# A change to a kernel

A Trainium2 kernel in raw Bass. Each change is traced through the code before it is run; then its result is given, and at the end why.

## The inputs

From the reference program:

~~~python
D_MODEL = 1024
BATCH = 1
SEQ = 1024
DEPTH = 1
SSM_WIDTH = D_MODEL // 2
SSM_GROUP = 16
SSM_GROUPS = SSM_WIDTH // SSM_GROUP
SSM_STATE = 64
SSM_CHUNK_MAX = 512
DT_MIN = 1e-3
DT_MAX = 1e-1
ATTN_HEADS = 8
HEAD_DIM = 64
ATTN_WIDTH = ATTN_HEADS * HEAD_DIM
IDX_HEADS = 8
IDX_DIM = 64
IDX_SCALE = (IDX_HEADS * IDX_DIM) ** -0.5
TOPK_MAX = 256
Q_BLOCK = 128
RMS_EPS = 1e-6
IN_WIDTHS = (
    SSM_WIDTH,
    SSM_WIDTH,
    ATTN_WIDTH,
    HEAD_DIM,
    HEAD_DIM,
    ATTN_WIDTH,
    IDX_HEADS * IDX_DIM,
    IDX_DIM,
    IDX_HEADS,
    D_MODEL,
    D_MODEL,
)
IN_COLS = sum(IN_WIDTHS)
IN_SPLITS = tuple(int(s) for s in np.cumsum(IN_WIDTHS)[:-1])
D_MIX = 2 * D_MODEL
D_ATT = D_MIX // 2
ATT_HEAD_DIM = 64
ATT_HEADS = D_ATT // ATT_HEAD_DIM
ATT_STEPS = 128
DILATIONS = (1, 4, 16)
D_SSM = D_MIX - D_ATT
SSM_HEAD_DIM = 64
SSM_HEADS = D_SSM // SSM_HEAD_DIM
SSM_GROUPS_2 = 2
SSM_STATE_2 = 128
CONV_WIDTH = 4
CHUNK = 128
NORM_EPS = 1e-5
def setup_inputs(seed=0):
    out = dict(first_inputs(seed))
    for name, value in second_inputs(seed + 1).items():
        if name != "x":
            out[name + "_2"] = value
    return out
def setup_inputs(seed=0):
    import zlib
    import numpy as np
    out = dict(_drawn_inputs(seed))
    spreads = {}
    factors = {'norm_g': 8.0,
     'b_mod': 8.0,
     'a_re': 64.0,
     'a_im': 64.0,
     'b_re': 64.0,
     'b_im': 64.0,
     'c_re': 64.0,
     'c_im': 64.0,
     'log_dt': 64.0,
     'b_glu': 50.274,
     'conv_b_2': 3.46,
     'ln_b_2': 2.676}
    for name, (base, spread) in spreads.items():
        noise = np.random.default_rng([zlib.crc32(name.encode()), seed]).standard_normal(out[name].shape)
        drawn = base * np.exp(spread * noise) if base else spread * noise
        out[name] = __import__('jax').numpy.asarray(drawn.astype(out[name].dtype))
    for name, factor in factors.items():
        out[name] = (out[name] * factor).astype(out[name].dtype)
    return out
~~~

## The kernel

This version passes the check below. Parts that the changes do not touch are left out, as marked.

~~~python
from contextlib import ExitStack
import numpy as np
import concourse.bass as bass
from concourse import mybir
F32 = mybir.dt.float32
BF16 = mybir.dt.bfloat16
ALU = mybir.AluOpType
ACT = mybir.ActivationFunctionType
AX_X = mybir.AxisListType.X
P = 128
SEQ = 1024
D = 1024
KD = D // P
NT = SEQ // P
# ... lines 15 to 19 left out
SUB = 4
# ... lines 21 to 23 left out
DH = 64
TOPK = 256
IDX_SCALE = 512.0 ** -0.5
# ... lines 27 to 31 left out
RUN = P // RES
FAR = 7 * RUN
WINDOW = FAR + 2 * P
CHUNK = 128
CONV_TILES = 12
# ... lines 37 to 63 left out
def weight_plan():
    loads = ["small", "qi", "q", "xa", "za", "ga0", "ga1", "gb0", "glu",
             "zb", "ao", "gb1", "gate0", "gate1", "bo", "out0", "out1", "xbc0", "xbc1", "xbc2", "zs0", "zs1"]
    loads += ["pair0", "woS0", "woS1"] + [f"pair{j}" for j in range(1, 8)] + ["woA0", "woA1"]
    return loads
# ... lines 69 to 75 stand in the diff
    for j in range(8):
        count[f"pair{j}"] = len(PAIR_UNITS)
    units, first = [], {}
    for name in LOADS:
        first[name] = len(units)
# ... lines 81 to 85 left out
    a = first["xbc1"]
    first = {name: u + 3 * (u >= a) for name, u in first.items()}
    first["dt"] = a
    units[a:a] = [("dt", i) for i in range(3)]
    a = first["xbc2"]
# ... lines 91 to 99 stand in the diff
SPLIT_LOADS = [n for n in LOADS if n not in WHOLE]
LOW, HIGH = 0, 1
PRODUCTS = ((LOW, HIGH), (HIGH, LOW), (HIGH, HIGH))
# ... lines 103 to 126 left out
def layer_kernel(nc, x, mods, loads, params, consts, rows, alibi, out, x2_dram, gates_dram, q_dram, sums_dram):
    ctx = ExitStack()
    with ctx:
        def sb(name, shape):
            return ctx.enter_context(nc.sbuf_tensor(name, shape, F32))
        def sem(name):
            return ctx.enter_context(nc.semaphore(name))
        W = sb("W", [P, 2, LOADW])
        hT = sb("hT", [P, KD, SEQ])
        arena = sb("arena", [P, 31744])
# ... lines 137 to 139 left out
        ps = ctx.enter_context(nc.psum_tensor("ps", [P, 8, BANK], F32))
        def area(a, n, pattern=None, **k):
            v = arena[:, a:a + n]
            return v.rearrange(pattern, **k) if pattern else v
        def par(name):
            return pk[:, PARAMS[name]]
# ... lines 146 to 163 left out
        ident, tri, ones = con("ident"), con("tri"), con("ones")
# ... lines 165 to 202 left out
        Z = area(0, 8192, "p (t d) -> p t d", t=NT)
        xs = area(8192, 8192, "p (t d) -> p t d", t=NT)
        mixS = area(8192, 8192, "p (f t) -> p f t", f=KD)
        BTf = area(16384, 2048, "p (g t) -> p g t", g=2)
        CTf = area(18432, 2048, "p (g t) -> p g t", g=2)
        Btok = area(20480, 2048, "p (t g n) -> p t g n", t=NT, g=2)
        raw = [area(22528 + 1028 * s, 1028) for s in range(2)]
        acc = [area(24584 + 1024 * s, 1024) for s in range(2)]
        cxs = [area(26632 + 1024 * s, 1024) for s in range(2)]
        decay = [area(22528 + 1024 * s, 1024, "p (h l) -> p h l", h=8) for s in range(2)]
# ... lines 213 to 223 stand in the diff
        squared = area(28288, 512)
        TB = [area(28672 + 512 * x, WINDOW) for x in range(2)]
        dist, nlog = (pk[:, PARAMS["br"].start + WINDOW * n:PARAMS["br"].start + WINDOW * (n + 1)] for n in range(2))
        res = area(0, 8192, "p (t d) -> p t d", t=NT)
# ... lines 228 to 238 left out
        ssp = little(64)
# ... lines 240 to 257 left out
        dtr, dtv, adt, cst, ecs, dte, ctot = (small_junk[:, 128 * q:128 * q + 128] for q in range(7))
# ... lines 259 to 270 left out
        s_free = sem("unit_evacuated")
# ... lines 272 to 326 left out
        s_back = [sem(f"{n}_gate_back") for n in ("first", "second")]
        s_ht2 = sem("second_hT_written")
        s_dtv = sem("dt_vector")
        s_dtw = sem("dt_weights_kept")
        s_dta = sem("dt_scalar")
        s_conv = sem("channels_convolved")
        s_silu = sem("channels_activated")
        s_ct = sem("channels_transposed")
        s_xs = sem("channels_placed")
# ... lines 336 to 349 stand in the diff
                  ("att", ("squares", "mean", "root", "inverse")))}
        s_alibi = sem("alibi_loaded")
        s_ln = [sem(f"layernorm_{w}") for w in ("var", "root", "row")]
        s_out = sem("output_stored")
        s_att = [{w: sem(f"att1_{w}") for w in ("scores", "biased", "exp", "inverse", "scaled", "transposed", "copied",
                                                "weighted", "read")},
                 {w: sem(f"att2_{w}") for w in ("scores", "biased", "exp", "inverse", "scaled", "transposed", "copied",
                                                "weighted", "read")}]
        block = ctx.enter_context(nc.Block())
        def unit_end(name):
            return max(u for u, (load, _) in enumerate(UNITS) if load == name) + 1
# ... lines 361 to 366 stand in the diff
            q = u - FIRST["ga0"]
            return q % 2, q // 2
        def sc_at(i):
# ... lines 370 to 412 left out
        def _(sp):
            def load(n):
                if n >= 2:
                    sp.wait_ge(s_unit, unit_end(LOADS[n - 2]))
                    if n == 2:
                        sp.wait_ge(s_dtw, 1)
                else:
# ... lines 420 to 428 stand in the diff
            nc.sync.dma_start(XR0[:, 4:8, :], x[512:1024].rearrange("(t p) d -> p t d", p=P)).then_inc(s_x[1], 16)
            nc.sync.dma_start(ck[:, 0:256], consts[:, 0:256]).then_inc(s_con, 16)
            for m in range(4):
# ... lines 432 to 435 left out
            for n in range(1, len(LOADS)):
                load(n)
                name = LOADS[n - 1]
                if name == "xbc2":
                    sp.wait_ge(s_cume, 1)
                    nc.sync.dma_start(sums_dram, sumsT).then_inc(s_sums, 16)
                    sp.wait_ge(s_sums, 16)
# ... lines 443 to 449 stand in the diff
                        sp.wait_ge(s_free, FIRST["q"] + i + 1)
                        at_ = (i // 2) * SEQ + (i % 2) * 512
                        nc.sync.dma_start(q_dram[:, at_:at_ + 512], q_stage[i % 2]).then_inc(s_qst[i % 2], 16)
                if name == "zb":
                    for slot in range(2):
                        sp.wait_ge(s_qst[slot], 16 * 4)
                    nc.sync.dma_start(qT1.rearrange("p f t -> p (f t)"), q_dram).then_inc(s_qback, 16)
                if name in SPILLED:
                    for u in range(FIRST[name], unit_end(name)):
                        slot, _ = spill_slot(u)
                        at_ = (4 * int(name[2]) + UNITS[u][1] // 2) * SEQ + (UNITS[u][1] % 2) * 512
                        sp.wait_ge(s_free, u + 1)
                        nc.sync.dma_start(gates_dram[int(name[1] == "b"), :, at_:at_ + 512], stage[slot])\
                            .then_inc(s_spill[slot], 16)
            for t in range(NT):
                sp.wait_ge(s_ln[2], t + 1)
                nc.sync.dma_start(out[t * P:(t + 1) * P, :], res[:, t, :]).then_inc(s_out, 16)
            sp.wait_ge(s_out, 16 * NT)
        @block.gpsimd
        def _(pool):
            chain = [0]
            def link(ins):
                chain[0] += 1
                ins.then_inc(s_g, 1)
                pool.wait_ge(s_g, chain[0])
            def mult(o, a, b):
                return nc.gpsimd.tensor_tensor(o, a, b, ALU.mult)
# ... lines 477 to 517 left out
            def turns(b):
# ... lines 519 to 525 left out
                nc.gpsimd.tensor_tensor(sinT, cosT, sinT, ALU.subtract).then_inc(s_turn, 1)
                pool.wait_ge(s_turn, b + 1)
            def gelu_low(b):
                pool.wait_ge(s_ya, b + 1)
                v = yaT[:, b, :]
                nc.gpsimd.tensor_tensor(low(v), v, high(v), ALU.subtract).then_inc(s_yalow, 1)
# ... lines 532 to 547 left out
            for c in range(8):
# ... lines 549 to 551 left out
                pool.wait_ge(s_free, FIRST["glu"] + 2 * c + 2)
                link(mult(a, a, za))
                link(mult(za, a, s))
                nc.gpsimd.tensor_tensor(low(za), za, high(za), ALU.subtract).then_inc(s_comb, 1)
# ... lines 556 to 558 left out
            for i in range(16):
                if i == 4:
                    split("gb1")
                pool.wait_ge(s_free, FIRST["ao"] + i + 1)
# ... lines 563 to 565 left out
            def gated_low(m):
                i, j = items1[m][2:]
                pool.wait_ge(s_att[0]["read"], m + 1)
                v = ybT[:, j, i * P:(i + 1) * P]
                nc.gpsimd.tensor_tensor(low(v), v, high(v), ALU.subtract).then_inc(s_yblow, 1)
# ... lines 571 to 586 left out
            for i in range(16):
                pool.wait_ge(s_free, FIRST["bo"] + i + 1)
# ... lines 589 to 597 left out
            for i in range(16):
                name, t = OUT_ORDER[i]
                pool.wait_ge(s_free, FIRST["out0"] + i + 1)
# ... lines 601 to 607 left out
            nc.gpsimd.dma_start(nlog, alibi[1]).then_inc(s_alibi, 16)
            for t in range(NT):
                pool.wait_ge(s_x2, t + 1)
# ... lines 611 to 622 stand in the diff
            split("pair1")
            def pair_done(j):
                if j:
# ... lines 626 to 629 left out
                for half in range(2):
                    pool.wait_ge(s_yg, 2 * j + half + 1)
                    v = mixA[:, j, half * 512:half * 512 + 512]
                    nc.gpsimd.tensor_tensor(low(v), v, high(v), ALU.subtract).then_inc(s_alow, 1)
# ... lines 634 to 636 left out
            for j in range(8):
                if j >= 1:
                    pair_done(j - 1)
                if j == 7:
                    pool.wait_ge(s_unit, unit_end("pair7"))
                    pool.wait_ge(s_x2st, 16 * NT)
# ... lines 643 to 653 left out
        def _(pe):
            mm = nc.tensor.matmul
            def operands(name, i):
# ... lines 657 to 683 left out
                if name in ("out0", "out1", "zs0", "zs1"):
                    src = mT if name[0] == "o" else hT
# ... lines 686 to 690 left out
                if name[:2] == "wo":
                    src = mixS if name[2] == "S" else mixA
                    return KD, [(full, lambda k: acts(src, k, i * P, P), lambda k: weights(KD, k, 0, 512))]
                return KD, [(full, lambda k: weights(KD, k, (i // 2) * P, P), lambda k: acts(hT, k, half, 512))]
            def unit(u, share=None):
# ... lines 696 to 704 left out
                if before is not None and share != 1:
                    pe.wait_ge(s_free, before + 1)
                if name == "small" and i >= 4:
                    pe.wait_ge(s_free, FIRST["small"] + 2)
# ... lines 709 to 714 left out
                if name == "sums":
                    pe.wait_ge(s_con2, 16)
                    pe.wait_ge(s_dtv, 3)
                    mm(ps[:, unit_bank(u), 0:128], tri, adt, start=True, stop=True)
                    mm(ps[:, unit_bank(u), 128:256], ones, adt, start=True, stop=True)
                    mm(ps[:, unit_bank(u), 256:384], adt, tri, start=True, stop=True).then_inc(s_unit, 1)
                    return
                if name == "dt" and i == 2:
                    pe.wait_ge(s_free, FIRST["dt"] + 2)
# ... lines 724 to 736 left out
                for (cols, lhs, rhs), span in spans:
                    for k in span:
# ... lines 739 to 745 left out
                        for a, b in PRODUCTS:
                            last = mm(o, left[:, :, a], right[:, :, b], start=(k == 0 and (a, b) == PRODUCTS[0]),
                                      stop=(k == steps - 1 and (a, b) == PRODUCTS[-1]))
                if share != 0:
                    last.then_inc(s_unit, 1)
# ... lines 751 to 769 stand in the diff
                def weigh(m, g, b0, nb):
                    i = items[m][2]
                    pe.wait_ge(sems["copied"], 2 * g + 2)
                    if b0 == 0 and m >= 1:
                        pe.wait_ge(sems["read"], m)
# ... lines 775 to 815 left out
            def window_attention(sems, items, filler):
                def scores(n):
                    j, i = items[n][3], items[n][2]
                    if i == 0:
                        pe.wait_ge(s_free, FIRST[f"pair{j}"] + 4)
# ... lines 821 to 827 left out
                    if far:
                        for r in range(RES):
                            for x in range(2):
                                at_ = i * P + RUN * r
# ... lines 832 to 835 left out
                def turn(m):
                    i, g = items[m][2], item_group[m]
                    far, near = far_keys(i), min(i + 1, 2)
                    for x in range(2):
# ... lines 840 to 843 left out
                        for back in range(near):
                            b = near_place(i, back)
                            at_ = far + (near - 1 - back) * P
# ... lines 847 to 867 left out
                def weigh(m):
# ... lines 869 to 871 left out
                        pe.wait_ge(sems["read"], m // 2)
# ... lines 873 to 882 left out
                    for c in range(0, far_turned(i), P):
                        n = min(P, far_turned(i) - c)
                        for r in range(RES):
                            for x in range(2):
                                at_ = 2 * P + c + RUN * r
# ... lines 888 to 953 left out
            pe.wait_ge(s_free, unit_end("xa"))
# ... lines 955 to 997 left out
            pe.wait_ge(s_free, unit_end("ao"))
# ... lines 999 to 1008 left out
            pe.wait_ge(s_att[0]["read"], 32)
# ... lines 1010 to 1032 left out
            unit(FIRST["xbc0"])
            unit(FIRST["xbc0"] + 1)
            turn_x2(range(8, 16))
# ... lines 1036 to 1048 stand in the diff
                if ct == 4:
                    units("dt")
                if ct == 8:
                    units("sums")
# ... lines 1053 to 1095 stand in the diff
            def next_pair(n, place):
                j, i = n // 8 + 1, n % 8
                if j < 8 and n < 64:
                    u = FIRST[f"pair{j}"]
                    unit(u + i, place)
            pe.wait_ge(s_free, unit_end("woS1"))
            window_attention(s_att[1], items2, next_pair)
            pe.wait_ge(s_att[1]["read"], 32)
# ... lines 1104 to 1110 left out
            last.then_inc(s_nrm["att"][0], 1)
# ... lines 1112 to 1117 left out
        def _(act):
            A = nc.scalar.activation
            chain = [0]
            def link(ins):
                chain[0] += 1
                ins.then_inc(s_a, 1)
                act.wait_ge(s_a, chain[0])
            def evac(u):
# ... lines 1126 to 1140 left out
                elif name == "xa":
# ... lines 1142 to 1148 left out
                    last.then_inc(s_free, 2)
# ... lines 1150 to 1222 left out
            def pair_attention(sems, items, tiles, width, extra):
                for n in range(len(items)):
                    keys = width(items[n][2])
                    for x in range(2):
                        act.wait_ge(sems["biased"], 2 * n + x + 1)
                        t = tiles["rows"][n % 2][x][:, 0:keys]
                        A(t, t, ACT.Exp, bias=mneg4[:, (n % 2) * 2 + x:(n % 2) * 2 + x + 1], scale=-1.0,
                          accum_out=den[:, (n % 2) * 2 + x:(n % 2) * 2 + x + 1]).then_inc(sems["exp"], 1)
# ... lines 1231 to 1239 left out
            for half in range(2):
# ... lines 1241 to 1243 left out
                for t in range(4):
                    last = A(square_junk[t], XR0[:, 4 * half + t, :], ACT.Square,
                             accum_out=ss[:, 4 * half + t:4 * half + t + 1])
# ... lines 1247 to 1270 left out
            for n in range(6 * HEADS1):
# ... lines 1272 to 1276 left out
                A(relu_sl[n % 2][:, 0:keys], ps[:, b:b + 2, :].rearrange("p a b -> p (a b)")[:, 0:keys], ACT.Relu,
                  scale=IDX_SCALE).then_inc(s_ixr, 1)
# ... lines 1279 to 1281 left out
            for b in range(4):
# ... lines 1283 to 1285 left out
                A(sinT, sinT, ACT.Sin, scale=SIN_SCALE).then_inc(s_trig, 1)
# ... lines 1287 to 1298 left out
                for j in range(4):
                    for s in range(SUB):
                        dst = yaT[32 * j:32 * j + 32, b, :].rearrange("p (c s) -> p s c", s=SUB)[:, s, :]
# ... lines 1302 to 1320 left out
            def x2_norm(t):
# ... lines 1322 to 1324 left out
                A(x2_junk[t % 2], XR[:, t, :], ACT.Square, accum_out=ss[:, t:t + 1]).then_inc(s_x2n[0], 1)
# ... lines 1326 to 1345 left out
            evac(FIRST["xbc0"] + 3)
            def steps():
                evacs("dt")
                act.wait_ge(s_dtv, 1)
# ... lines 1350 to 1361 stand in the diff
                if ct == 8:
                    evacs("sums")
                    act.wait_ge(s_dtv, 4)
                    A(dte, dte, ACT.Exp).then_inc(s_cume, 1)
                if ct >= 2:
                    for half in range(2):
# ... lines 1368 to 1402 stand in the diff
                j, i = n // 8 + 1, n % 8
                if j < 8:
                    u = FIRST[f"pair{j}"]
                    if place == 1:
# ... lines 1407 to 1411 left out
            act.wait_ge(s_nrm["att"][1], 1)
            A(rs, rs, ACT.Sqrt).then_inc(s_nrm["att"][2], 1)
# ... lines 1414 to 1417 left out
        def _(dve):
            chain = [0]
            V = nc.vector
            def link(ins):
                chain[0] += 1
                ins.then_inc(s_v, 1)
                dve.wait_ge(s_v, chain[0])
            def mult(o, a, b):
                return V.tensor_tensor(o, a, b, ALU.mult)
            def pair_attention(sems, items, groups, tiles, bias_of, close):
# ... lines 1428 to 1433 left out
                def closing(m):
                    dve.wait_ge(sems["weighted"], products(groups, m))
                    close(m, ps[:, 1, 0:P]).then_inc(sems["read"], 1)
# ... lines 1437 to 1459 left out
            def window_attention(sems, items, bias_of, close, extra):
# ... lines 1461 to 1476 left out
                def v_copies(n):
                    (j, what), g = V_TURNS[n], v_group[n]
                    for c in range(2):
# ... lines 1480 to 1484 left out
                        else:
                            V.tensor_copy(pair_vT[j % 2][:, c * 512:c * 512 + 512], ps[:, 6 + c, :]).then_inc(sems["copied"], 1)
                for n in range(len(items) + 2):
                    if n < len(items):
# ... lines 1489 to 1492 left out
                        for x in range(2):
                            at_ = (n % 2) * 2 + x
# ... lines 1495 to 1501 left out
                        close(n - 3, ps[:, 1, 0:2 * P]).then_inc(sems["read"], 1)
# ... lines 1503 to 1619 left out
            def counts(levels):
                for b, i in enumerate(COUNTED):
                    last = V.tensor_scalar(junk[b], sc_at(i), levels[b], None, ALU.is_ge, ALU.add,
                                           accum_out=count3[:, b:b + 1])
                    if b == 0:
                        chain[0] += 1
                        last.then_inc(s_v, 1)
                        first = chain[0]
# ... lines 1628 to 1751 left out
            dve.wait_ge(s_free, unit_end("zb"))
# ... lines 1753 to 1757 left out
            def split_out(name):
# ... lines 1759 to 1762 left out
                V.tensor_tensor(low(w), w, high(w), ALU.subtract).then_inc(s_pack, 1)
            split_out("out0")
            for i in range(16):
                dve.wait_ge(s_comb, 25 + i)
                m = mT[:, i % 8, (i // 8) * 512:(i // 8) * 512 + 512]
                V.tensor_tensor(low(m), m, high(m), ALU.subtract).then_inc(s_mlow, 1)
            dve.wait_ge(s_free, unit_end("gate1"))
# ... lines 1770 to 1782 left out
            def x2_low(some):
                for n in some:
# ... lines 1785 to 1787 left out
                    V.tensor_tensor(low(v), ps[:, 4 + n % 4, :], high(v), ALU.subtract).then_inc(s_ht2, 1)
# ... lines 1789 to 1798 left out
            def steps():
                dve.wait_ge(s_free, FIRST["dt"] + 3)
                link(V.tensor_tensor(by_chunk(dtr), by_chunk(dtr), par("dtb").unsqueeze(1).to_broadcast([P, NT, 16]),
                                     ALU.add))
                link(V.tensor_scalar(dtv, dtr, -1.0, None, ALU.mult))
                V.tensor_tensor(dtv, dtv, dtr, ALU.max).then_inc(s_dtv, 1)
                dve.wait_ge(s_dta, 1)
# ... lines 1806 to 1815 stand in the diff
                    steps()
                if ct == 8:
                    dve.wait_ge(s_cume, 1)
                    V.tensor_tensor(dte, dte, cst, ALU.subtract).then_inc(s_dtv, 1)
                dve.wait_ge(s_free, conv_ready(ct))
                if ct >= 2:
                    dve.wait_ge(s_silu, ct - 1)
                a = acc[ct % 2]
                link(V.tensor_scalar(a, raw[ct % 2][:, 0:1024], par("convw")[:, 4 * ct:4 * ct + 1], None, ALU.mult))
                for w in range(1, 4):
                    ins = V.scalar_tensor_tensor(a, raw[ct % 2][:, w:w + 1024],
                                                 par("convw")[:, 4 * ct + w:4 * ct + w + 1], a, ALU.mult, ALU.add)
                    if w < 3:
# ... lines 1829 to 1873 stand in the diff
                dve.wait_ge(s_gated, m + 1)
            def pair_gate_made(j, h):
                u = FIRST[f"pair{j}"] + PAIR_UNITS.index(("z", h))
                dve.wait_ge(s_tanh, 2 * j + h + 1)
                v = pair_gate(j)[:, h * 512:h * 512 + 512]
                V.scalar_tensor_tensor(v, v, 1.0, ps[:, unit_bank(u), :], ALU.add, ALU.mult).then_inc(s_free, 1)
# ... lines 1880 to 1883 left out
            dve.wait_ge(s_nrm["ssm"][0], 16)
            link(V.tensor_reduce(rss, ssp[:, 0:2 * NT].rearrange("p (t j) -> p t j", t=NT), AX_X, ALU.add))
            V.tensor_scalar(rss, rss, 1.0 / D, NORM_EPS, ALU.mult, ALU.add).then_inc(s_nrm["ssm"][1], 1)
            inverse_roots(rss, s_nrm["ssm"][3], (s_nrm["ssm"][2], 1))
            for n in range(16):
                dve.wait_ge(s_mixh, n + 1)
                k, half = turned(n)
# ... lines 1891 to 1898 stand in the diff
            def bias2(it, x):
                j, i = it[3], it[2]
                t = TB[x]
# ... lines 1902 to 1904 left out
            def close2(m, o):
                j, i = m // 8, m % 8
                if i == 0:
                    dve.wait_ge(s_free, unit_end(f"pair{j}"))
# ... lines 1909 to 1921 left out
            dve.wait_ge(s_nrm["att"][0], 1)
            V.tensor_scalar(rs, ps[:, 4, 0:NT], 1.0 / D, NORM_EPS, ALU.mult, ALU.add).then_inc(s_nrm["att"][1], 1)
            inverse_roots(rs, s_nrm["att"][3], (s_nrm["att"][2], 1))
            dve.wait_ge(s_nrm["att"][3], 1)
            inv = rs
            inv_ln = rss
            def row_norm(t):
                row, mean, root = res[:, t, :], row_mean[:, t, 0:1], inv_ln[:, t:t + 1]
# ... lines 1930 to 1934 left out
                V.scalar_tensor_tensor(row, row, root, lnb, ALU.mult, ALU.add).then_inc(s_ln[2], 1)
            for u in range(FIRST["woA0"], len(UNITS)):
# ... lines 1937 to 1941 left out
                V.scalar_tensor_tensor(v, ps[:, unit_bank(u), :], inv[:, t:t + 1], v, ALU.mult, ALU.add).then_inc(s_free, 1)
                dve.wait_ge(s_free, u + 1)
# ... lines 1944 to 1948 left out
def arrange(inputs):
# ... lines 1950 to 1962 left out
    q2, k2, v2, z2, zs2, xbc2, dt2 = np.split(w_in2, np.cumsum([1024, 1024, 1024, 1024, 1024, 1536]), axis=1)
    made = {
# ... lines 1965 to 1967 left out
    for n in range(6):
        made[f"mod{n}" if n < 4 else f"gate{n - 4}"] = a["w_mod"][0][:, 512 * n:512 * n + 512]
    for n in range(2):
# ... lines 1971 to 1978 stand in the diff
    for j in range(2):
        cols = slice(512 * j, 512 * j + 512)
        made[f"woA{j}"], made[f"woS{j}"] = a["w_out_2"][0][:1024, cols], a["w_out_2"][0][1024:, cols]
    loads = np.stack([tiles(made[n]) for n in LOADS])
    mods = np.stack([tiles(made[f"mod{n}"]) for n in range(4)])
    params = np.zeros((P, NPARAM), np.float32)
    def put(name, v):
        params[:, PARAMS[name]] = v
    def by_state(v):
        return v.reshape(16, 2, 64).transpose(1, 2, 0).reshape(P, 16)
    def by_feature(v):
        return v.reshape(-1, P).T
# ... lines 1991 to 1995 left out
    for n, s in (("cr", "c_re"), ("ci", "c_im")):
        put(n, a[s][0].reshape(16, 2, PG, 64).transpose(1, 3, 0, 2).reshape(P, 256))
    put("dskip", np.tile(a["d_skip"][0].reshape(16, 32).T, (4, 1)))
    put("c", by_feature(a["c"][0]))
    put("normg", by_feature(a["norm_g"][0]))
# ... lines 2001 to 2008 stand in the diff
    put("ssmg", by_feature(a["ssm_norm_g_2"][0]))
    rows = np.ascontiguousarray(np.broadcast_to(np.stack(
        [a["b_mod"][0][2048:], a["final_g"], a["ln_g_2"][0], a["ln_b_2"][0]])[:, None, :], (4, P, D)))
    r = np.arange(P)
    consts = np.zeros((P, NCONST), np.float32)
    token = RES * (r % RUN) + r // RUN
    ahead = (r[None, :] > r[:, None]).astype(np.float32)
# ... lines 2016 to 2043 left out
~~~

## The check

Each version is built for the chip and then run in the instruction-level simulator with its race detector on. The run must end, and the outputs must be finite and agree with the reference within bounds. A version can fail by a data race, a semaphore race, a deadlock, NaN or inf, wrong values, a read of memory that it has not written, or a refusal by the build. The simulator fills memory that was never written with NaN and refuses most reads of bytes that still belong to an earlier tile.

## Change 1, to the kernel above

~~~diff
--- before.py
+++ after.py
@@ -69,7 +69,11 @@
 LOADS = weight_plan()
 PAIR_UNITS = (("q", 0), ("q", 1), ("k", 0), ("k", 1), ("v", 0), ("v", 1), ("z", 0), ("z", 1))
 FIRST_HALF, SECOND_HALF = 0, 1
-BETWEEN_TURNS = tuple((i, share) for i in range(len(PAIR_UNITS)) for share in (FIRST_HALF, SECOND_HALF))
+AHEAD = 2
+EARLY_PAIR = 4
+BETWEEN_TURNS = {4 * n + 2 * share: (EARLY_PAIR + n, share) for n in range(4) for share in (FIRST_HALF, SECOND_HALF)}
+CHANNELS = (8, 10, 0, 1, 2, 3, 9, 11, 4, 5, 6, 7)
+TURNED = [p for p, ch in enumerate(CHANNELS) if ch < 10]
 OUT_ORDER = [(f"out{c}", 4 * half + t) for half in range(2) for c in range(2) for t in range(4)]
 def unit_plan():
     count = {"small": 6, "glu": 16, "ao": 16, "bo": 16, "gate0": 1, "gate1": 1}
@@ -91,9 +95,6 @@
     first = {name: u + (u >= a) for name, u in first.items()}
     first["sums"] = a
     units[a:a] = [("sums", 0)]
-    a = first["zs0"]
-    units[a:a + 16] = [(f"zs{m % 2}", m // 2) for m in range(16)]
-    first["zs1"] = a + 1
     return units, first
 UNITS, FIRST = unit_plan()
 WHOLE = {"small", "qi", "q", "gate0", "gate1"}
@@ -213,11 +214,11 @@
         xg = [area(24576 + 512 * s, 512) for s in range(2)]
         xgd = [area(25600 + 512 * s, 512) for s in range(2)]
         hst = area(26624, 1024)
-        cbm = [area(27648, 128), area(29312, 128)]
+        cbm = [area(29312, 128), area(31488, 128)]
         sums_rows = [area(29440 + 1024 * s, 1024, "p (h l) -> p h l", h=8) for s in range(2)]
-        yt = area(27776, 1024)
+        yt = area(27648, 512)
         yt2 = area(28800, 512)
-        pair_q, pair_k, pair_vT = ([area(16384 + 1024 * (3 * s + n), 1024) for s in range(2)] for n in range(3))
+        pair_q, pair_vT, pair_k = ([area(16384 + 1024 * (3 * s + n), 1024) for s in range(2)] for n in range(3))
         pair_v = [v.rearrange("p (t c) -> p t c", t=NT) for v in pair_vT]
         mixA = area(8192, 8192, "p (f t) -> p f t", f=KD)
         pair_far = [area(24576 + 1024 * s, 1024, "p (c r f) -> p c r f", c=2, r=RES) for s in range(2)]
@@ -336,14 +337,14 @@
         s_sums = sem("decay_sums_stored")
         s_rows = [sem(f"decay_rows_loaded{i}") for i in range(2)]
         s_cume = sem("decay_sums_copied")
-        s_csb = sem("decay_rows_made")
-        s_dif = sem("decay_rows_read")
+        s_csb = sem("chunk_scores_made")
+        s_cbm = sem("chunk_scores_masked")
+        s_rel = sem("decay_differences_made")
         s_xg = sem("scaled_inputs_ready")
         s_dec = sem("decays_ready")
         s_mt = sem("masked_products_ready")
         s_yd = sem("chunk_outputs_made")
         s_yo = sem("chunk_outputs_read")
-        s_st = sem("state_zeroed")
         s_gated = sem("chunks_gated")
         s_nrm = {n: [sem(f"{n}_{w}") for w in names] for n, names in
                  (("ssm", ("squares", "mean", "root", "inverse", "transposed", "placed")),
@@ -361,6 +362,10 @@
         def conv_ready(ct):
             i = {0: 2, 1: 3}.get(ct, 2 * (ct % 4) + 1)
             return FIRST[f"xbc{ct // 4}"] + i + 1
+        def turns_of(p):
+            return sum(q <= p for q in TURNED)
+        def chunk_of(m):
+            return m % NT, m // NT
         def spill_slot(u):
             if UNITS[u][0] == "gb1":
                 return 2, u - FIRST["gb1"]
@@ -420,9 +425,10 @@
                     sp.wait_ge(s_mcol, n + 1)
                 nc.sync.dma_start(W[:, n % 2, :], loads[n]).then_inc(s_w[n % 2], 16)
             def sums_row(m):
+                c, g = chunk_of(m)
                 if m >= 2:
-                    sp.wait_ge(s_dif, m - 1)
-                row = sums_dram[8 * m:8 * m + 8, :].rearrange("h l -> (h l)").unsqueeze(0).to_broadcast([P, 1024])
+                    sp.wait_ge(s_dec, m - 1)
+                row = sums_dram[16 * c + 8 * g:16 * c + 8 * g + 8, :].rearrange("h l -> (h l)").unsqueeze(0).to_broadcast([P, 1024])
                 nc.sync.dma_start(sums_rows[m % 2].rearrange("p h l -> p (h l)"), row).then_inc(s_rows[m % 2], 16)
             nc.sync.dma_start(pk[:, 0:EARLY_PARAMS], params[:, 0:EARLY_PARAMS]).then_inc(s_par, 16)
             nc.sync.dma_start(XR0[:, 0:4, :], x[0:512].rearrange("(t p) d -> p t d", p=P)).then_inc(s_x[0], 16)
@@ -443,7 +449,10 @@
                     sums_row(0)
                     sums_row(1)
                 if name == "zs0":
-                    for m in range(2, 16):
+                    for m in range(2, 7):
+                        sums_row(m)
+                if name == "zs1":
+                    for m in range(7, 16):
                         sums_row(m)
                 if name == "q":
                     for i in range(8):
@@ -611,12 +620,6 @@
                 nc.gpsimd.dma_start(x2_dram[t], XR[:, t, :]).then_inc(s_x2st, 16)
             for name in ("xbc1", "xbc2", "zs0", "zs1"):
                 split(name)
-            for m in range(16):
-                pool.wait_ge(s_dec, m + 1)
-                pool.wait_ge(s_dif, m + 1)
-                d = decay[m % 2]
-                mult(d, d, cbm[m % 2].unsqueeze(1).to_broadcast([P, 8, CHUNK])).then_inc(s_mt, 1)
-                pool.wait_ge(s_mt, m + 1)
             split("pair0")
             split("woS0")
             split("woS1")
@@ -751,19 +754,18 @@
             def units(name):
                 for u in range(FIRST[name], unit_end(name)):
                     unit(u)
-            def turn_tiles(src, rows_made, per_half, made, read, between=None):
+            def turn_tiles(src, rows_made, made, read, between):
                 for n in range(16):
                     k, half = turned(n)
-                    if k == 0:
-                        pe.wait_ge(rows_made, per_half * (half + 1))
+                    if n == 0:
+                        pe.wait_ge(rows_made, 16)
                     if n >= 4:
                         pe.wait_ge(read, n - 3)
                     for j in range(4):
                         last = nc.tensor.transpose(ps[:, 4 + n % 4, j * P:(j + 1) * P],
                                                    src[:, 4 * half + j, k * P:(k + 1) * P], ident)
                     last.then_inc(made, 1)
-                    if between is not None:
-                        between(n)
+                    between(n)
             halves = (slice(0, DH), slice(DH, P))
             def pair_attention(sems, items, groups, q_of, k_of, v_of, tiles, filler):
                 pending = []
@@ -1036,13 +1038,14 @@
             pe.wait_ge(s_ht2, 16)
             unit(FIRST["xbc0"] + 2)
             unit(FIRST["xbc0"] + 3)
-            def turn_channels(ct):
-                pe.wait_ge(s_silu, ct + 1)
-                src = cxs[ct % 2] if ct < 8 else BTf[:, ct - 8, :]
-                if ct >= 2:
-                    pe.wait_ge(s_xs, ct - 1)
+            def turn_channels(p):
+                ch, n = CHANNELS[p], turns_of(p) - 1
+                pe.wait_ge(s_silu, p + 1)
+                src = cxs[p % 2] if ch < 8 else BTf[:, ch - 8, :]
+                if n >= 2:
+                    pe.wait_ge(s_xs, n - 1)
                 for t in range(NT):
-                    last = nc.tensor.transpose(ps[:, 4 + 2 * (ct % 2) + t // 4, (t % 4) * P:(t % 4 + 1) * P],
+                    last = nc.tensor.transpose(ps[:, 4 + 2 * (n % 2) + t // 4, (t % 4) * P:(t % 4 + 1) * P],
                                                src[:, t * P:(t + 1) * P], ident)
                 last.then_inc(s_ct, 1)
             for ct in range(CONV_TILES):
@@ -1053,43 +1056,50 @@
                 if ct >= 2:
                     for half in range(2):
                         unit(FIRST[f"xbc{ct // 4}"] + 2 * (ct % 4) + half)
-                if 2 <= ct < 12:
+                if ct - 2 in TURNED:
                     turn_channels(ct - 2)
-            pe.wait_ge(s_xs, 10)
             def chunk_scores(m):
-                c, g = m // 2, m % 2
+                c, g = chunk_of(m)
                 if m:
-                    pe.wait_ge(s_dif, m)
+                    pe.wait_ge(s_cbm, m)
                 mm(ps[:, 4, 0:P], BTf[:, g, c * P:(c + 1) * P], CTf[:, g, c * P:(c + 1) * P], start=True,
                    stop=True).then_inc(s_csb, 1)
-            pe.wait_ge(s_free, FIRST["zs0"])
-            pe.wait_ge(s_silu, 12)
-            pe.wait_ge(s_st, 1)
-            pe.wait_ge(s_dtv, 4)
+            ahead = FIRST["zs0"]
+            unit(ahead)
+            turn_channels(10)
+            unit(ahead + 1)
+            turn_channels(11)
+            pe.wait_ge(s_xs, 9)
             chunk_scores(0)
-            unit(FIRST["zs0"])
+            unit(ahead + AHEAD)
+            pe.wait_ge(s_xs, 10)
             for m in range(16):
-                c, g = m // 2, m % 2
+                c, g = chunk_of(m)
                 if m + 1 < 16:
                     chunk_scores(m + 1)
-                    unit(FIRST["zs0"] + m + 1)
+                if m:
+                    unit(ahead + AHEAD + m)
                 pe.wait_ge(s_mt, m + 1)
                 pe.wait_ge(s_xg, m + 1)
                 if m:
                     pe.wait_ge(s_yo, m)
                 for h in range(8):
-                    mm(ps[:, 5, h * DH:(h + 1) * DH], decay[m % 2][:, h, :], xg[m % 2][:, h * DH:(h + 1) * DH],
-                       start=True, stop=True)
-                mm(ps[:, 6, :], CTf[:, g, c * P:(c + 1) * P], hst[:, g * 512:g * 512 + 512], start=True, stop=True)
-                mm(ps[:, 7, :], Btok[:, c, g, :], xgd[m % 2], start=True, stop=True).then_inc(s_yd, 1)
+                    last = mm(ps[:, 5, h * DH:(h + 1) * DH], decay[m % 2][:, h, :], xg[m % 2][:, h * DH:(h + 1) * DH],
+                              start=True, stop=True)
+                if c > 0:
+                    last = mm(ps[:, 6, :], CTf[:, g, c * P:(c + 1) * P], hst[:, g * 512:g * 512 + 512], start=True,
+                              stop=True)
+                if c < NT - 1:
+                    last = mm(ps[:, 7, :], Btok[:, c, g, :], xgd[m % 2], start=True, stop=True)
+                last.then_inc(s_yd, 1)
+            for u in range(ahead + AHEAD + 16, FIRST["pair0"] + EARLY_PAIR):
+                unit(u)
             pe.wait_ge(s_yo, 16)
-            def between_turns(e):
-                if e < len(BETWEEN_TURNS):
-                    i, share = BETWEEN_TURNS[e]
+            def between_turns(n):
+                if n in BETWEEN_TURNS:
+                    i, share = BETWEEN_TURNS[n]
                     unit(FIRST["pair0"] + i, share)
-            between_turns(0)
-            between_turns(1)
-            turn_tiles(Z, s_gated, 8, s_nrm["ssm"][4], s_nrm["ssm"][5], lambda n: between_turns(n + 2))
+            turn_tiles(Z, s_gated, s_nrm["ssm"][4], s_nrm["ssm"][5], between_turns)
             pe.wait_ge(s_nrm["ssm"][5], 16)
             units("woS0")
             units("woS1")
@@ -1350,12 +1360,14 @@
                 link(A(dtv, dtv, ACT.Exp, scale=-1.0))
                 A(aexp, par("alog"), ACT.Exp)
                 A(dtv, dtv, ACT.Ln, bias=1.0).then_inc(s_dta, 1)
-            def activate(ct):
-                act.wait_ge(s_conv, ct + 1)
-                if 2 <= ct < 8:
-                    act.wait_ge(s_ct, ct - 1)
-                dst = cxs[ct % 2] if ct < 8 else (BTf[:, ct - 8, :] if ct < 10 else CTf[:, ct - 10, :])
-                A(dst, acc[ct % 2], ACT.Silu, bias=par("convb")[:, ct:ct + 1]).then_inc(s_silu, 1)
+            def activate(p):
+                ch = CHANNELS[p]
+                act.wait_ge(s_conv, p + 1)
+                users = [q for q in TURNED if q < p and q % 2 == p % 2 and CHANNELS[q] < 8]
+                if ch < 8 and users:
+                    act.wait_ge(s_ct, turns_of(users[-1]))
+                dst = cxs[p % 2] if ch < 8 else (BTf[:, ch - 8, :] if ch < 10 else CTf[:, ch - 10, :])
+                A(dst, acc[p % 2], ACT.Silu, bias=par("convb")[:, p:p + 1]).then_inc(s_silu, 1)
             for ct in range(CONV_TILES):
                 if ct == 4:
                     steps()
@@ -1368,35 +1380,60 @@
                         evac(FIRST[f"xbc{ct // 4}"] + 2 * (ct % 4) + half)
                 if ct >= 1:
                     activate(ct - 1)
+            def differences(m):
+                c, g = chunk_of(m)
+                act.wait_ge(s_rows[m % 2], 16 * (m // 2 + 1))
+                for h in range(8):
+                    v = sums_rows[m % 2][:, h, :]
+                    own = cst[:, c * 16 + g * 8 + h:c * 16 + g * 8 + h + 1]
+                    last = A(v, v, ACT.Relu, bias=own, scale=-1.0)
+                last.then_inc(s_rel, 1)
+            def decays(m):
+                act.wait_ge(s_rel, m + 1)
+                if m >= 2:
+                    act.wait_ge(s_yd, m - 1)
+                A(decay[m % 2], sums_rows[m % 2], ACT.Exp, scale=-1.0).then_inc(s_dec, 1)
+            differences(0)
+            differences(1)
             activate(CONV_TILES - 1)
             act.wait_ge(s_x2st, 16 * NT)
+            evac(FIRST["zs0"])
+            act.wait_ge(s_conv, CONV_TILES)
+            decays(0)
+            decays(1)
+            evac(FIRST["zs0"] + 1)
+            differences(2)
+            evac(FIRST["zs0"] + AHEAD)
             def gated_squares(m):
+                c, g = chunk_of(m)
                 act.wait_ge(s_gated, m + 1)
                 if m:
                     act.wait_ge(s_nrm["ssm"][0], m)
-                A(squared, Z[:, m // 2, (m % 2) * 512:(m % 2) * 512 + 512], ACT.Square,
-                  accum_out=ssp[:, m:m + 1]).then_inc(s_nrm["ssm"][0], 1)
+                A(squared, Z[:, c, g * 512:g * 512 + 512], ACT.Square,
+                  accum_out=ssp[:, 2 * c + g:2 * c + g + 1]).then_inc(s_nrm["ssm"][0], 1)
             for m in range(16):
-                act.wait_ge(s_dif, m + 1)
-                A(decay[m % 2], decay[m % 2], ACT.Exp).then_inc(s_dec, 1)
-                evac(FIRST["zs0"] + m)
-                if m >= 2:
-                    gated_squares(m - 2)
-            gated_squares(14)
+                if m + 2 < 16:
+                    decays(m + 2)
+                if m + 3 < 16:
+                    differences(m + 3)
+                if m >= 1:
+                    gated_squares(m - 1)
+                if m + 1 < 16:
+                    evac(FIRST["zs0"] + AHEAD + m + 1)
+            for u in range(FIRST["zs0"] + AHEAD + 16, FIRST["pair0"] + EARLY_PAIR):
+                evac(u)
             gated_squares(15)
             act.wait_ge(s_nrm["ssm"][1], 1)
             A(rss, rss, ACT.Sqrt).then_inc(s_nrm["ssm"][2], 1)
-            def between_turns(e):
-                if e < len(BETWEEN_TURNS) and BETWEEN_TURNS[e][1] == SECOND_HALF:
-                    evac(FIRST["pair0"] + BETWEEN_TURNS[e][0])
-            between_turns(0)
-            between_turns(1)
+            def between_turns(n):
+                if n in BETWEEN_TURNS and BETWEEN_TURNS[n][1] == SECOND_HALF:
+                    evac(FIRST["pair0"] + BETWEEN_TURNS[n][0])
             for n in range(16):
                 act.wait_ge(s_nrm["ssm"][4], n + 1)
                 k, half = turned(n)
                 A(high(mixS[:, k, half * 512:half * 512 + 512]), ps[:, 4 + n % 4, :], ACT.Copy,
                   scale=par("ssmg")[:, k:k + 1]).then_inc(s_mixh, 1)
-                between_turns(n + 2)
+                between_turns(n)
             evacs("woS0")
             evacs("woS1")
             def next_pair(n, place):
@@ -1806,10 +1843,11 @@
                 link(V.scalar_tensor_tensor(dtv, dtr, 0.0, dtv, ALU.max, ALU.add))
                 link(mult(by_chunk(adt), by_chunk(dtv), aexp.unsqueeze(1).to_broadcast([P, NT, 16])))
                 V.tensor_scalar(adt, adt, -1.0, None, ALU.mult).then_inc(s_dtv, 2)
-            def place(ct):
-                dve.wait_ge(s_ct, ct + 1)
-                src = ps[:, 4 + 2 * (ct % 2):6 + 2 * (ct % 2), :].rearrange("p a (t c) -> p (a t) c", t=4)
-                dst = xs[:, :, ct * P:(ct + 1) * P] if ct < 8 else Btok[:, :, ct - 8, :]
+            def place(p):
+                ch, n = CHANNELS[p], turns_of(p) - 1
+                dve.wait_ge(s_ct, n + 1)
+                src = ps[:, 4 + 2 * (n % 2):6 + 2 * (n % 2), :].rearrange("p a (t c) -> p (a t) c", t=4)
+                dst = xs[:, :, ch * P:(ch + 1) * P] if ch < 8 else Btok[:, :, ch - 8, :]
                 V.tensor_copy(dst, src).then_inc(s_xs, 1)
             for ct in range(CONV_TILES):
                 if ct == 4:
@@ -1829,45 +1867,65 @@
                         link(ins)
                     else:
                         ins.then_inc(s_conv, 1)
-                if ct >= 2:
+                if ct - 2 in TURNED:
                     place(ct - 2)
+            place(10)
             dve.wait_ge(s_conv, CONV_TILES)
             dve.wait_ge(s_silu, CONV_TILES)
-            V.memset(hst, 0.0).then_inc(s_st, 1)
             dve.wait_ge(s_cume, 2)
             def heads(v):
                 return v.rearrange("p (h d) -> p h d", h=8)
-            def per_head(v, m, w=DH):
-                at_ = (m // 2) * 16 + (m % 2) * 8
-                return v[:, at_:at_ + 8].unsqueeze(2).to_broadcast([P, 8, w])
-            def decay_inputs(m):
-                c, g = m // 2, m % 2
-                dve.wait_ge(s_rows[m % 2], 16 * (m // 2 + 1))
+            def per_head(v, m):
+                c, g = chunk_of(m)
+                return v[:, c * 16 + g * 8:c * 16 + g * 8 + 8].unsqueeze(2).to_broadcast([P, 8, DH])
+            def masked_scores(m):
+                dve.wait_ge(s_csb, m + 1)
+                mult(cbm[m % 2], ps[:, 4, 0:P], tri).then_inc(s_cbm, 1)
+            def scaled_inputs(m):
+                c, g = chunk_of(m)
                 if m >= 2:
                     dve.wait_ge(s_yd, m - 1)
-                d = decay[m % 2]
-                link(V.tensor_tensor(d, sums_rows[m % 2], per_head(cst, m, CHUNK), ALU.subtract))
-                V.tensor_scalar(d, d, 0.0, None, ALU.min)
-                dve.wait_ge(s_csb, m + 1)
-                mult(cbm[m % 2], ps[:, 4, 0:P], tri).then_inc(s_dif, 1)
                 x_ = xs[:, c, g * 512:g * 512 + 512]
+                if c == NT - 1:
+                    mult(heads(xg[m % 2]), heads(x_), per_head(dtv, m)).then_inc(s_xg, 1)
+                    return
                 link(mult(heads(xg[m % 2]), heads(x_), per_head(dtv, m)))
                 mult(heads(xgd[m % 2]), heads(xg[m % 2]), per_head(dte, m)).then_inc(s_xg, 1)
-            decay_inputs(0)
+            def masked_products(m):
+                dve.wait_ge(s_dec, m + 1)
+                dve.wait_ge(s_cbm, m + 1)
+                d = decay[m % 2]
+                mult(d, d, cbm[m % 2].unsqueeze(1).to_broadcast([P, 8, CHUNK])).then_inc(s_mt, 1)
+            scaled_inputs(0)
+            masked_scores(0)
+            place(11)
+            masked_products(0)
             for m in range(16):
-                c, g = m // 2, m % 2
+                c, g = chunk_of(m)
                 if m + 1 < 16:
-                    decay_inputs(m + 1)
+                    masked_scores(m + 1)
+                    scaled_inputs(m + 1)
+                    masked_products(m + 1)
                 x_ = xs[:, c, g * 512:g * 512 + 512]
                 y = yt[:, 0:512]
                 link(mult(heads(yt2), heads(x_), par("dskip2")[:, g * 8:g * 8 + 8].unsqueeze(2).to_broadcast([P, 8, DH])))
                 dve.wait_ge(s_yd, m + 1)
                 H = hst[:, g * 512:g * 512 + 512]
-                mult(heads(H), heads(H), per_head(ctot, m))
-                V.tensor_tensor(yt2, yt2, ps[:, 5, :], ALU.add)
-                link(mult(heads(y), heads(ps[:, 6, :]), per_head(ecs, m)))
-                V.tensor_tensor(H, H, ps[:, 7, :], ALU.add).then_inc(s_yo, 1)
-                link(V.tensor_tensor(y, y, yt2, ALU.add))
+                if c == 0:
+                    V.tensor_tensor(y, yt2, ps[:, 5, :], ALU.add)
+                    V.tensor_copy(H, ps[:, 7, :]).then_inc(s_yo, 1)
+                else:
+                    if c < NT - 1:
+                        mult(heads(H), heads(H), per_head(ctot, m))
+                    V.tensor_tensor(yt2, yt2, ps[:, 5, :], ALU.add)
+                    y_made = mult(heads(y), heads(ps[:, 6, :]), per_head(ecs, m))
+                    if c < NT - 1:
+                        link(y_made)
+                        V.tensor_tensor(H, H, ps[:, 7, :], ALU.add).then_inc(s_yo, 1)
+                    else:
+                        y_made.then_inc(s_yo, 1)
+                        dve.wait_ge(s_yo, m + 1)
+                    V.tensor_tensor(y, y, yt2, ALU.add)
                 dve.wait_ge(s_free, FIRST["zs0"] + m + 1)
                 z_ = Z[:, c, g * 512:g * 512 + 512]
                 mult(z_, z_, y).then_inc(s_gated, 1)
@@ -1891,8 +1949,8 @@
                 v = mixS[:, k, half * 512:half * 512 + 512]
                 V.scalar_tensor_tensor(low(v), ps[:, 4 + n % 4, :], par("ssmg")[:, k:k + 1], high(v),
                                        ALU.mult, ALU.subtract).then_inc(s_nrm["ssm"][5], 1)
-                if n + 2 < len(BETWEEN_TURNS):
-                    i, share = BETWEEN_TURNS[n + 2]
+                if n in BETWEEN_TURNS:
+                    i, share = BETWEEN_TURNS[n]
                     if PAIR_UNITS[i][0] == "z" and share == SECOND_HALF:
                         pair_gate_made(0, PAIR_UNITS[i][1])
             dve.wait_ge(s_alibi, 32)
@@ -1971,8 +2029,9 @@
         cols = slice(512 * n, 512 * n + 512)
         made[f"ga{n}"], made[f"gb{n}"] = at["ga"][:, cols], at["gb"][:, cols]
         made[f"out{n}"], made[f"zs{n}"] = a["w_out"][0][:, cols], zs2[:, cols]
+    order = np.concatenate([np.arange(P * ch, P * ch + P) for ch in CHANNELS])
     for n in range(3):
-        made[f"xbc{n}"] = xbc2[:, 512 * n:512 * n + 512]
+        made[f"xbc{n}"] = xbc2[:, order[512 * n:512 * n + 512]]
     for j in range(8):
         cols = slice(128 * j, 128 * j + 128)
         made[f"pair{j}"] = np.concatenate([q2[:, cols], k2[:, cols], v2[:, cols], z2[:, cols]], axis=1)
@@ -2001,8 +2060,8 @@
     put("bshift", by_feature(a["b_mod"][0][:1024]))
     put("bscale", by_feature(a["b_mod"][0][1024:2048]))
     put("bglu", by_feature(a["b_glu"][0]))
-    put("convw", a["conv_w_2"][0].T.reshape(12, P, 4).transpose(1, 0, 2).reshape(P, 48))
-    put("convb", by_feature(a["conv_b_2"][0]))
+    put("convw", a["conv_w_2"][0].T[order].reshape(12, P, 4).transpose(1, 0, 2).reshape(P, 48))
+    put("convb", by_feature(a["conv_b_2"][0][order]))
     for n, s in (("dtb", "dt_bias_2"), ("alog", "a_log_2"), ("dskip2", "d_skip_2")):
         put(n, np.broadcast_to(a[s][0], (P, 16)))
     put("attg", by_feature(a["att_norm_g_2"][0]))
~~~

### Trace

1. Hunks in order.
   - Plan: `AHEAD`, `EARLY_PAIR`, `BETWEEN_TURNS` as a dict, `CHANNELS`, `TURNED`; the zs0/zs1 interleave is dropped.
   - Arena: `cbm`, `yt` moved, `pair_k`/`pair_vT` exchanged.
   - Semaphores: `s_cbm`, `s_rel` replace `s_dif`, `s_st`; helpers `turns_of`, `chunk_of`.
   - SP: row loads wait on `s_dec`, rows 2..6 after zs1's load, 7..15 after pair0's.
   - Pool: the decay-by-score product is removed.
   - PE: `turn_tiles`, `turn_channels`, banks 4..7, chunk loop, early pair units.
   - ACT: `activate` by position, new `differences`, `decays`, evacuation order.
   - DVE: `place`, masked scores and products, chunk loop.
   - Host: xbc columns, `convw`, `convb` reordered.

2. Channel order. Positions hold 8,10,0,1,2,3,9,11,4,5,6,7. `TURNED` is 0,2,3,4,5,6,8,9,10,11, ten entries. The host applies the same `order` to weight columns, `convw` and `convb`, and the kernel indexes those by position and destinations by `ch`. First trip: position 0 goes to BTf group 0. Position 2 has no earlier cxs user. Middle: position 8 waits `s_ct` 4, the turn of position 4. Last: position 11 waits `s_ct` 8, the turn of position 9. Each wait names the last reader of its cxs slot, so the values are consistent.

3. Can `place` and the turns collide in PSUM? Turn n uses banks 4,5 (even) or 6,7 (odd) and waits `s_xs` n-1. Position 10 is n=8 and waits 7; position 11 is n=9 and waits 8. `chunk_scores(0)` writes bank 4 after `s_xs` 9, when `place(10)` has read banks 4,5. Banks 6,7 are first reused after `s_xs` 10. Closed.

4. Arena sums. `yt` is 27648..28160, `squared` 28288..28800, `yt2` 28800..29312, `cbm[0]` 29312..29440, `sums_rows` 29440..31488, `cbm[1]` 31488..31616, under 31744. `yt` and `hst` overlap cxs. Their first writes follow `s_yd` 1, and PE issues turns 10 and 11 before those matmuls; the Trainium skill states that matmuls complete in program order. Decay overlaps raw, and ACT waits `s_conv` 12 before `decays(0)`. xg overlaps acc, and DVE waits `s_silu` 12. These close.

5. Decay rows. `differences(m)` makes relu(own - v), and `decays(m)` makes exp of its negative, which equals exp(min(v - own, 0)). `decays` waits `s_rel` m+1. SP refills slot m%2 after `s_dec` m-1, which means `decays(m-2)` has read it. For m=2 the wait is 1; for m=15 it is 14. `cst` is ready for `differences(0)`: ACT passed `s_dtv` 4, which DVE raised after `s_cume` 1. `decays(m)` overwrites decay after `s_yd` m-1. Closed.

6. Does SP deadlock at row 7? That row is loaded after pair0's load, which waits for the end of zs0, unit ahead+7. PE issues it at m=5. ACT asks for row 7 in `differences(7)` at its m=4. PE reaches m=5 with `decays(4)` (ACT m=2), `masked_scores(5)` (DVE m=4) and earlier evacuations such as ahead+3 (ACT m=0) and ahead+5 (ACT m=2). None needs row 7. At the end, row 15 waits `s_dec` 14, raised without it. No cycle.

7. Units. The three before the loop are ahead..ahead+2, then m=1..15 gives ahead+3..ahead+17, then ahead+18 and +19 follow. With 8+8 zs units the last four are pair0's q and k. `pair_q[0]` at 16384 lies on BTf group 0, and `pair_k[0]` at 18432 on CTf group 0. Both groups are last read at m=7, since `chunk_of` runs all g=0 first. Pair evacuation lines are left out; the printed addresses are consistent.

8. DVE inputs. `scaled_inputs(0)` reads xs columns 0..511, placed by positions 2..5. `place(10)` waited `s_ct` 9, and PE waited `s_xs` 7 before that turn, so these writes are complete. At m=7 and m=15 xgd is skipped and PE skips its matmul too. `masked_products(m)` waits `s_cbm` m+1, covering cbm on the same engine. H written at c=0 is read a chunk later, after `s_yd` that follows PE's wait on `s_yo`. These close.

9. Who orders y in the chunk loop? Before the change the line was `link(V.tensor_tensor(y, y, yt2, ALU.add))`, which raises `s_v` and waits on it. Now it reads `V.tensor_tensor(y, y, yt2, ALU.add)`, with no increment. Next come `dve.wait_ge(s_free, FIRST["zs0"] + m + 1)` and `mult(z_, z_, y)`, which reads all 512 columns of y. Could the `s_free` wait close it? That count is raised by ACT's `evac(FIRST["zs0"] + m)`. For m=9 that evacuation is issued at ACT's m=6, before this add, and nothing in it depends on y. The wait can already be met.

10. Other branches. At c=0, `V.tensor_tensor(y, yt2, ps[:, 5, :], ALU.add)` has no increment; the following `V.tensor_copy(H, ...)` raises `s_yo`, but DVE does not wait on `s_yo` there before the mult. PE's next answer through `s_yd` is awaited only in the next trip. At c=7, `dve.wait_ge(s_yo, m + 1)` covers `y_made`, not the add after it. For c=1..6 `link(y_made)` also precedes the add. The read of y is therefore uncovered in all 16 trips. The Trainium skill's Vector page says the pipeline drain does not make a same-engine read-after-write safe: with no semaphore and no op between, the tail of the tile can be read stale. Here c≥1 has no engine op between the add and the mult.

11. Weighing. Deadlock, bank conflicts and channel order close on printed counts. The removed `link` leaves a write and a read of `yt` on DVE that no semaphore orders, met first at m=0 and again with adjacent instructions from m=1. The surrounding code links its other dependent vector operations. The expected first failure is the detector reporting y in `mult(z_, z_, y)`.

Verdict before the run: it fails with a data race (chance of passing: 10 in 100).

### Result

The version failed with a data race.

~~~text
RaceCondition: Single-core race (core 0)
READ(arena) without proper synchronization with prior op WRITE(arena) which is DVE instruction #1243, but this READ is only synchronized with DVE instructions through #1242.
Prior Instruction I-15916 : DVE TensorTensor wait:S[chunk_outputs_made]>=1 out=[dt.float32@arena_set+27648:[[31744, 128], [1, 512]]] in=[dt.float32@arena_set+28800:[[31744, 128], [1, 512]], dt.float32@ps_set+2560:[[4096, 128], [1, 512]]] op=AluOpType.add 
Current Instruction I-15919 : DVE TensorTensor wait:S[unit_evacuated]>=173 out=[dt.float32@arena_set:[[31744, 128], [1, 512]]] in=[dt.float32@arena_set:[[31744, 128], [1, 512]], dt.float32@arena_set+27648:[[31744, 128], [1, 512]]] op=AluOpType.mult  update:S[chunks_gated]++1
~~~

## Trying a fix

Steps 9 and 10 found it: I-15916 (#1243) is trip 0's add into `y` at arena 27648; I-15919, `mult(z_, z_, y)`, is synchronized only through #1242. Both branch adds need completion before that read, so each gets `link`, which counts and waits on `s_v`.

~~~diff
--- before.py
+++ after.py
@@ -1913,5 +1913,5 @@
                 H = hst[:, g * 512:g * 512 + 512]
                 if c == 0:
-                    V.tensor_tensor(y, yt2, ps[:, 5, :], ALU.add)
+                    link(V.tensor_tensor(y, yt2, ps[:, 5, :], ALU.add))
                     V.tensor_copy(H, ps[:, 7, :]).then_inc(s_yo, 1)
                 else:
@@ -1926,5 +1926,5 @@
                         y_made.then_inc(s_yo, 1)
                         dve.wait_ge(s_yo, m + 1)
-                    V.tensor_tensor(y, y, yt2, ALU.add)
+                    link(V.tensor_tensor(y, y, yt2, ALU.add))
                 dve.wait_ge(s_free, FIRST["zs0"] + m + 1)
                 z_ = Z[:, c, g * 512:g * 512 + 512]
~~~

Each trip now waits for its final write of `y` before the gate multiplication. `link` counts both branches through one chain, and neither add waits on work that depends on its own completion, so no cycle arises. `s_yo` still rises once per trip. Arena and PSUM places stay the same. The main risk is a later fault hidden by this early stop, such as the early pair units, whose evacuation lines are left out. Chance of passing: 83 in 100.

The patched version passed the check.

The run confirms that waiting on both adds before the gate multiplication clears the race and that no later fault stops the check; the patched version was not run on a chip. It cures the fault. At `c == 0` it gives up one overlap: the copy into `H`, and so its `s_yo` count, now waits for the add. The two hunks were not tested apart. The printed code shows no other place to mend.

## Why change 1 failed

The message reports a DVE read of `y` that is not synchronized with the DVE write before it. The rule is on the Trainium skill's Vector page: the pipeline drain does not make such a same-engine read after a write safe, and a semaphore does. Before the change, one final `link(V.tensor_tensor(y, y, yt2, ALU.add))` protected every trip.

On a chip, the skill page measured that one intervening DVE op removes the staleness, and the copy stands between at c=0, so the reported pair may come out right. At c=1 to 7 add and multiply are adjacent engine operations, but the page's stale tail was measured with a copy of the tail alone, and this multiply reads all 512 columns; whether harm comes there is open (not run).

The trace in hindsight. The forecast before the change's run was right. Step 9 decided it by comparing the removed `link` with the bare add, and step 10 found the `c == 0` form that the message reports. One false detail: step 11 says "again with adjacent instructions from m=1", but `chunk_of(8)` is (0, 1), so at m=8 the copy stands between; adjacency holds in 14 of 16 trips. Step 7 rested partly on left-out pair evacuation lines, as it said. The patched version keeps the new schedule, row loads and channel order, so the doubts of steps 2 to 8 about deadlock, banks and overlaps are settled for the simulator only.

To carry over. When a change splits one linked vector operation into branches, check in every branch that the last write of the buffer raises, or is followed by a compute operation of that engine that raises, a semaphore which the same engine awaits before the read, or that an explicit drain stands between them; a wait on another engine's count does not cover it unless that count was raised only after the write completed.
